# A change to a kernel

A Trainium2 kernel in Tile. Each change is traced through the code before it is run; then its result is given, and at the end why.

## The inputs

From the reference program:

~~~python
D_MODEL = 1024
BATCH = 1
SEQ = 128
DEPTH = 2
DEC_BATCH = 1
DEC_SEQ = 256
PAST_LEN = 128
GRID_W = 64
HEAD_DIM = 64
N_HEADS_A = 8
N_KV_A = 2
REP_A = N_HEADS_A // N_KV_A
N_HEADS_C = 4
SSM_WIDTH = 256
SSM_GROUP = 16
SSM_GROUPS = SSM_WIDTH // SSM_GROUP
SSM_STATE = 64
NA_WIN_R = 8
NA_WIN_C = 16
Q_BLOCK = 128
D_FF = -(-8 * D_MODEL // (3 * 256)) * 256
ROPE_THETA = 10000.0
ROT_HALF = HEAD_DIM // 2
ROT_FREQS = ROT_HALF // 2
WIDTH_A = N_HEADS_A * HEAD_DIM
KV_WIDTH_A = N_KV_A * HEAD_DIM
WIDTH_C = N_HEADS_C * HEAD_DIM
N_BRANCH = 3
IN_WIDTH = WIDTH_A + 2 * KV_WIDTH_A + SSM_WIDTH + 3 * WIDTH_C + N_BRANCH * D_MODEL
EPS = 1e-6
kernel_name = "hybrid_flow_backbone_ctx_prefix_step"
F32 = jnp.float32
~~~

The reference program's inputs, by name, type and shape:

~~~text
x_prompt: float32 [1, 128, 1024]
x_sample: float32 [1, 256, 1024]
c: float32 [1, 1024]
cache_ga_k: float32 [1, 2, 128, 2, 64]
cache_ga_v: float32 [1, 2, 128, 2, 64]
cache_na_k: float32 [1, 2, 128, 4, 64]
cache_na_v: float32 [1, 2, 128, 4, 64]
state_ssm: float32 [1, 2, 2, 2, 16, 64]
c_ctx: float32 [1024]
w_mod: float32 [2, 1024, 6144]
b_mod: float32 [2, 6144]
norm1_g: float32 [2, 1024]
w_in: float32 [2, 1024, 4864]
qn_g: float32 [2, 64]
kn_g: float32 [2, 64]
ssm_lam_re: float32 [2, 2, 16, 64]
ssm_lam_im: float32 [2, 2, 16, 64]
ssm_log_step: float32 [2, 2, 16]
ssm_b_re: float32 [2, 2, 16, 64, 16]
ssm_b_im: float32 [2, 2, 16, 64, 16]
ssm_c_re: float32 [2, 2, 16, 16, 64]
ssm_c_im: float32 [2, 2, 16, 16, 64]
ssm_d: float32 [2, 256]
ssm_w_glu: float32 [2, 256, 256]
na_bias: float32 [2, 4, 15, 31]
w_br_a: float32 [2, 512, 1024]
w_br_b: float32 [2, 256, 1024]
w_br_c: float32 [2, 256, 1024]
w_out: float32 [2, 1024, 1024]
norm2_g: float32 [2, 1024]
w_ffn_gu: float32 [2, 1024, 5632]
w_ffn_d: float32 [2, 2816, 1024]
final_g: float32 [1024]
~~~

## The kernel

This version passes the check below. Parts that the changes do not touch are left out, as marked.

~~~python
import math
from contextlib import ExitStack
import numpy as np
import concourse.bacc as bacc
import concourse.bass as bass
import concourse.tile as tile
from concourse import mybir
from concourse.bass_utils import run_bass_kernel_spmd
F32 = mybir.dt.float32
F32R = mybir.dt.float32r
I32 = mybir.dt.int32
AF = mybir.ActivationFunctionType
OP = mybir.AluOpType
AX = mybir.AxisListType
L = 2
D = 1024
KT = 8
T = 384
TP = 128
TS = 256
GRID_W = 64
HD = 64
PAST = 128
DFF = 2816
NF = DFF // 128
EPS = 1e-6
GROUPS = ((0, TP, 0), (TP, T, 1))
THIRDS = ((0, 8), (8, 15), (15, 22))
NPOS = 98
NCOL = 97
MASKED = -1e30
O_E, O_G, O_T, O_TAB = 0, 4096, 8192, 9216
O_U4, O_UD, O_Z, O_FREE = 12352, 13128, 14152, 14928
O_QG = 3456
O_KA, O_KC, O_QA, O_QC, O_VX, O_ATT = 4992, 6016, 7040, 8576, 9344, 9728
N_EARLY = (8, 11)
GATE_SLOTS = [O_FREE + T * i for i in range(11)] + [T * i for i in range(13)]
MOD_RAW = ((O_UD, O_FREE + 8 * T), (O_U4, O_U4 + 1024))
def rev(ap):
    n = ap.shape[-1]
    q = ap[:, n - 1:n]
    return bass.AP(tensor=q.tensor, offset=q.offset, ap=[list(q.ap[0]), [-1, n]])
class Net:
    def __init__(self, ctx, tc, a, o):
        self.ctx, self.tc, self.nc, self.a, self.o = ctx, tc, tc.nc, a, o
        pool = lambda n, b=1: ctx.enter_context(tc.tile_pool(name=n, bufs=b))
        psum = lambda n, b: ctx.enter_context(
            tc.tile_pool(name=n, bufs=b, space=bass.MemoryType.PSUM))
        self.const = pool("const")
        self.small = pool("small", 2)
        self.tmp = pool("tmp", 5)
        self.wraw = pool("wraw", 3)
        self.whi = pool("whi", 3)
# ... lines 54 to 59 left out
        self.ar = pool("arena").tile([128, 19152], F32, name="arena")
        qkv = self.qkv = pool("qkv").tile([128, 4608], F32, name="qkv")
# ... lines 62 to 64 left out
        self.pm = psum("pm", 2)
        self.pss = psum("pss", 4)
        self.pt = psum("pt", 2)
    def at(self, o, *dims):
        n = math.prod(dims)
        ap = self.ar[:, o:o + n]
        names = "abcd"[:len(dims)]
        if len(dims) > 1:
            ap = ap.rearrange(f"p ({' '.join(names)}) -> p {' '.join(names)}",
                              **{c: x for c, x in zip(names[1:], dims[1:])})
        return ap
    def acc(self, i=None):
        i = self.rot("acc", 6) if i is None else i
        if i in (3, 4):
            return self.pm.tile([128, 512], F32, name="pm")
        return self.pss.tile([128, 512], F32, name="ps")
    def fill(self, us):
        while us > 0 and self.filler is not None:
            c = next(self.filler, None)
            if c is None:
                self.filler = None
                return
            if c < 0:
                return
            us -= c
    def drain(self):
        while self.filler is not None:
            self.fill(1e9)
    def rot(self, key, n):
        i = self.rots.get(key, 0)
        self.rots[key] = i + 1
        return i % n
    def dump(self, name, ap):
        if name in self.o:
            self.nc.gpsimd.dma_start(self.o[name], ap)
    def wsplit(self, src, n=1024):
        nc = self.nc
        with self.tc.high_priority(offset=2000):
            raw = self.wraw.tile([128, 1024], F32, name="raw")
            self.weights = nc.sync.dma_start(raw[:, :n], src)
        with self.tc.high_priority(offset=self.ahead):
            hi = self.whi.tile([128, 1024], F32R, name="hi")
            nc.scalar.copy(hi[:, :n], raw[:, :n])
            lo = self.wlo.tile([128, 1024], F32R, name="lo")
            nc.vector.tensor_tensor(lo[:, :n], raw[:, :n], hi.bitcast(F32)[:, :n], op=OP.subtract)
        return hi, lo
    def mm3(self, ps, wh, wl, xh, xl, start, stop):
        mm = self.nc.tensor.matmul
        mm(ps, lhsT=wh, rhs=xh, start=start, stop=False)
        mm(ps, lhsT=wh, rhs=xl, start=False, stop=False)
        mm(ps, lhsT=wl, rhs=xh, start=False, stop=stop)
    def rsqrt(self, src, n, scale, eps):
        v = self.nc.vector
        x = self.small.tile([128, 32], F32, name="rs_x")[:, :n]
        h = self.small.tile([128, 32], F32, name="rs_h")[:, :n]
        t = self.small.tile([128, 32], F32, name="rs_t")[:, :n]
        yi = self.small.tile([128, 32], I32, name="rs_i")[:, :n]
        r = self.small.tile([128, 32], F32, name="rs_r")[:, :n]
        v.tensor_scalar(x, src, scale, eps, op0=OP.mult, op1=OP.add)
# ... lines 124 to 133 left out
    def load_consts(self):
        nc, a, c = self.nc, self.a, self.const
        self.cT = c.tile([128, KT, 2], F32, name="cT")
        with self.tc.high_priority(offset=4000):
            nc.sync.dma_start(self.cT.rearrange("p k g -> p (k g)"), a["cT"])
            self.xT = c.tile([128, KT, T], F32, name="xT")
# ... lines 140 to 142 left out
        self.s5lam = c.tile([128, 3, L, 16], F32, name="s5lam")
        nc.scalar.dma_start(self.s5lam.rearrange("p a l u -> p (a l u)"), a["s5lam"])
        self.ident = c.tile([128, 128], F32, name="ident")
        nc.gpsimd.dma_start(self.ident, a["ident"])
        self.sel = c.tile([128, 10], F32, name="sel")
        nc.gpsimd.dma_start(self.sel, a["sel"])
        self.gains = c.tile([128, 2 * L + 1, KT], F32, name="gains")
        nc.gpsimd.dma_start(self.gains.rearrange("p a k -> p (a k)"), a["gains"])
        self.bmod = c.tile([128, L, 48], F32, name="bmod")
        nc.gpsimd.dma_start(self.bmod.rearrange("p l m -> p (l m)"), a["bmod"])
        self.rope = c.tile([128, 2, 2, HD], F32, name="rope")
        nc.gpsimd.dma_start(self.rope.rearrange("p a t d -> p (a t d)"), a["rope"])
        self.ones = c.tile([128, 1], F32, name="ones")
        nc.vector.memset(self.ones, 1.0)
        self.mod = [c.tile([128, 48, 2], F32, name=f"mod{l}") for l in range(L)]
    def cond(self):
        nc = self.nc
        with self.tc.high_priority(offset=4000):
            t = self.small.tile([128, KT, 2], F32, name="ct")
            nc.scalar.activation(t, self.cT, AF.Tanh, scale=0.5)
            nc.vector.tensor_scalar(t, t, 1.0, 0.5, op0=OP.add, op1=OP.mult)
            self.cs = self.const.tile([128, KT, 2], F32, name="cs")
            nc.vector.tensor_tensor(self.cs, t, self.cT, op=OP.mult)
            self.cs0 = self.const.tile([128, 4, 32], F32, name="cs0")
            nc.vector.memset(self.cs0, 0.0)
            nc.vector.tensor_copy(self.cs0[:, :, 0:2], self.cs[:, 0:4])
    def modvec(self, l, s):
        nc = self.nc
        ps = self.pss.tile([128, 512], F32, name="ps")
        for k in range(KT):
            with self.tc.high_priority(offset=2000):
# ... lines 174 to 176 left out
                else:
                    raw = self.wraw.tile([128, 1024], F32, name="raw")
# ... lines 179 to 189 left out
        m4 = self.small.tile([128, 256], F32, name="m4", bufs=1)
# ... lines 191 to 193 left out
    def flush_mod(self):
# ... lines 195 to 199 left out
        pf = self.pt.tile([128, 512], F32, name="pt")
# ... lines 201 to 208 left out
    def mod_pieces(self, n):
        for _ in range(n):
            c = next(self.modq, None)
            if c is None:
                return
            yield c
    def mod_steps(self, n):
        for _ in self.mod_pieces(n):
            pass
    def section(self, l, i):
        return self.mod[l][:, i * KT:(i + 1) * KT, :]
    def norm_sum(self, k):
        nc = self.nc
        if k == 0:
            self.ssq = self.tmp.tile([128, T], F32, name="ssq", bufs=1)
            nc.scalar.activation(self.ssq, self.xT[:, 0, :], AF.Square)
        else:
            sq = self.tmp.tile([128, T], F32, name="tp")
            nc.scalar.activation(sq, self.xT[:, k, :], AF.Square)
            nc.vector.tensor_tensor(self.ssq, self.ssq, sq, op=OP.add)
    def norm_rs(self):
        nc = self.nc
        ps = self.pt.tile([128, 512], F32, name="pt")
        for t in range(3):
            nc.tensor.matmul(ps[:, t:t + 1], lhsT=self.ssq[:, t * 128:(t + 1) * 128],
                             rhs=self.ones, start=True, stop=True)
        return self.rsqrt(ps[:, 0:3], 3, 1.0 / D, EPS)
    def norm_bc(self, r, pool=None):
        pool = pool or self.pt
        bc = pool.tile([128, 512], F32, name="pm" if pool is self.pm else "pt")
        for t in range(3):
            self.nc.tensor.matmul(bc[:, t * 128:(t + 1) * 128],
                                  lhsT=r[:, t:t + 1].to_broadcast([128, 128]),
                                  rhs=self.ident, start=True, stop=True)
        return bc
    def scale_gain(self, l, which):
        am = self.small.tile([128, KT, 2], F32, name="am")
        self.nc.vector.scalar_tensor_tensor(
            am, self.section(l, 3 * which + 1), 1.0,
            self.gains[:, 2 * l + which, :, None].to_broadcast([128, KT, 2]),
            op0=OP.add, op1=OP.mult)
        return am
    def shift(self, l, which, k, tt, hh, hl):
        nc = self.nc
        sh = self.section(l, 3 * which)
        for c0, c1, g in GROUPS:
            self.hh_last = nc.scalar.activation(hh[:, k, c0:c1], tt[:, c0:c1], AF.Identity,
                                                bias=sh[:, k, g:g + 1])
        for c0, c1, g in GROUPS:
            self.shifted = nc.vector.scalar_tensor_tensor(hl[:, k, c0:c1], tt[:, c0:c1], sh[:, k, g:g + 1],
                                           hh.bitcast(F32)[:, k, c0:c1],
                                           op0=OP.add, op1=OP.subtract)
    def modulate(self, l, which, bc):
# ... lines 262 to 264 left out
        hh = self.hp.tile([128, KT, T], F32R, name="hh")
        hl = self.hp.tile([128, KT, T], F32R, name="hl")
        for k in range(KT):
            tt = self.tmp.tile([128, T], F32, name="tp")
# ... lines 269 to 274 left out
    def prep_step(self):
        if self.prep_left > 0:
            self.prep_left -= 1
            next(self.preps)
    def norm_mod(self, l, which):
        for _ in range(4):
            next(self.preps)
        r = self.norm_rs()
        for _ in self.preps:
            pass
        bc = self.norm_bc(r)
        self.flush_mod()
        with self.tc.high_priority(offset=150):
            return self.modulate(l, which, bc)
    def scaled_start(self, l):
        nc = self.nc
        self.am = self.scale_gain(l, 1)
        sh = self.section(l, 3)
        self.xh = self.actp.tile([128, KT, T + 2], F32R, name="ah")
        self.xl = self.actp.tile([128, KT, T + 2], F32R, name="al")
        nc.scalar.copy(self.xh[:, :, T:], sh)
        nc.vector.tensor_tensor(self.xl[:, :, T:], sh, self.xh.bitcast(F32)[:, :, T:],
                                op=OP.subtract)
    def scaled(self, k):
        nc = self.nc
        for c0, c1, g in GROUPS:
            nc.scalar.activation(self.xh[:, k, c0:c1], self.xT[:, k, c0:c1], AF.Copy,
                                 scale=self.am[:, k, g:g + 1])
        for c0, c1, g in GROUPS:
            nc.vector.scalar_tensor_tensor(self.xl[:, k, c0:c1], self.xT[:, k, c0:c1],
                                           self.am[:, k, g:g + 1],
                                           self.xh.bitcast(F32)[:, k, c0:c1],
                                           op0=OP.mult, op1=OP.subtract)
    def mod_col(self, d):
        nc = self.nc
        ps = self.pt.tile([128, 512], F32, name="pt")
# ... lines 311 to 322 left out
    def mod_row(self, d, ps, m4, bc):
# ... lines 324 to 331 left out
        am = self.small.tile([128, 2], F32, name="am1")
        nc.vector.tensor_scalar(am, mod[:, 1], 1.0, self.gains[:, 0, d:d + 1],
                                op0=OP.add, op1=OP.mult)
        tt = self.tmp.tile([128, T], F32, name="tp")
# ... lines 336 to 339 left out
    def tok_mms(self, ps, k, hi, lo, c, w):
        for t in range(3):
            ts = slice(t * 128, (t + 1) * 128)
            for i, (h, x) in enumerate(((self.hh, hi), (self.hh, lo), (self.hl, hi))):
                self.nc.tensor.matmul(ps[t][:, :w], lhsT=h[:, k, ts], rhs=x[:, c:c + w],
                                      start=k == 0 and i == 0, stop=k == KT - 1 and i == 2)
    def first(self, prep):
        nc = self.nc
        self.ahead = 2000
        self.hh = self.hp.tile([128, KT, T], F32R, name="hh")
        self.hl = self.hp.tile([128, KT, T], F32R, name="hl")
        with self.tc.high_priority(offset=1000):
# ... lines 352 to 355 left out
        with self.tc.high_priority(offset=1000):
            pb = self.norm_bc(r)
            bc = self.tmp.tile([128, T], F32, name="ssq", bufs=1)
# ... lines 359 to 362 left out
        ps = {n: [self.acc(3 * (n == 0) + t) for t in range(3)] for n in (1, 0)}
# ... lines 364 to 412 left out
    def u_transpose(self, t, h):
# ... lines 414 to 423 left out
        ps = self.pt.tile([128, 4, 128], F32, name="pt")
# ... lines 425 to 434 left out
    def exp_exact(self, pool, dst, src, n):
        v = self.nc.vector
        x = pool.tile([128, n], F32, name="ee_x", bufs=1)
        k = pool.tile([128, n], F32, name="ee_k", bufs=1)
        q = pool.tile([128, n], F32, name="ee_q", bufs=1)
        ki = pool.tile([128, n], I32, name="ee_i", bufs=1)
# ... lines 441 to 452 left out
    def s5_lambda(self, pool):
# ... lines 454 to 457 left out
        lr, li, ls = lam[:, 0], lam[:, 1], lam[:, 2]
        mk = lambda nm: pool.tile([128, n], F32, name="sl_" + nm, bufs=1)
        kp = lambda nm: self.const.tile([128, L, 16], F32, name="s5_" + nm)
# ... lines 461 to 464 left out
        st, mag, th, k, r, r2, sn, cn, t1, t2 = [mk(s) for s in
                                                ("st", "mag", "th", "k", "r", "r2", "sn", "cn",
                                                 "t1", "t2")]
# ... lines 468 to 508 left out
        for l in range(L):
            s3 = sn[:, l * 16:(l + 1) * 16]
            v.tensor_copy(self.phi[:, l, 0:8], s3[:, 0:8])
            v.tensor_scalar(self.phi[:, l, 8:16], s3[:, 8:16], -1.0, None, op0=OP.mult)
    def cmul(self, e, tmp, dr, di, ar, ai, br, bi, n, neg=False):
        t = [tmp[:, i, :, :n] for i in range(4)]
        e.tensor_tensor(t[0], ar, br, op=OP.mult)
        e.tensor_tensor(t[1], ai, bi, op=OP.mult)
        e.tensor_tensor(t[2], ai, br, op=OP.mult)
        e.tensor_tensor(t[3], ar, bi, op=OP.mult)
        e.tensor_tensor(dr, t[0], t[1], op=OP.add if neg else OP.subtract)
        e.tensor_tensor(di, t[2], t[3], op=OP.subtract if neg else OP.add)
# ... lines 521 to 548 left out
    def s5_prep(self, l):
        nc, a = self.nc, self.a
        v = nc.vector
        s5d = self.small.tile([128, 8], F32, name="s5d", bufs=1)
        nc.scalar.dma_start(s5d, a["s5d"][l])
        self.h0 = self.small.tile([128, 2, 16], F32, name="h0", bufs=1)
        nc.scalar.dma_start(self.h0.rearrange("p r u -> p (r u)"), a["s5h0"][l])
        E = self.E = self.at(O_E, 16, 2, 128).rearrange("p u r (a b) -> p u r a b", b=32)
        G = self.G = self.at(O_G, 16, 2, 128)
        TT = self.TT = self.at(O_T, 8, 4, 32)
# ... lines 559 to 561 left out
        for d in range(2):
# ... lines 563 to 568 left out
            GN = G[:, us].rearrange("p u r (a b) -> p u r a b", b=32)
# ... lines 570 to 589 left out
            kp = self.pt.tile([128, 16, 32], F32, name="pt")[:, 0:8]
# ... lines 591 to 605 left out
            for u in range(0, 8, 2):
                ps = self.pt.tile([128, 4, 128], F32, name="pt")
# ... lines 608 to 616 left out
    def s5_scan(self, l, pool):
# ... lines 618 to 620 left out
        so = self.small.tile([128, 2, 16], F32, name="so", bufs=1)
        z = self.at(O_Z, 8, NCOL)
        tt = lambda d, x, y, op: v.tensor_tensor(d, x, y, op=op)
        mk = lambda nm, b=1: pool.tile([128, 4, NPOS], F32, name=nm, bufs=b)
        def bmm(h, d):
            br = self.pss.tile([128, 4, 128], F32, name="ps")
            bi = self.pss.tile([128, 4, 128], F32, name="ps")
            for i in range(4):
                for r, b in ((0, br), (1, bi)):
                    nc.tensor.matmul(b[:, i, 0:NCOL], lhsT=G[:, 8 * d + 4 * h + i, r, :],
                                     rhs=u4[:, 4 * h + i, :], start=True, stop=True)
            return br, bi
        todo = [(0, 1), (1, 0), (1, 1)]
        bq = [bmm(0, 0)]
        for h in range(2):
            H = {}
            for d in range(2):
# ... lines 638 to 654 left out
                tt(gr[:, :, off:off + NCOL], tn[0], tn[1], OP.add)
                tt(gi[:, :, off:off + NCOL], tn[2], tn[3], OP.subtract)
                dc = mk("s_dc")
                v.tensor_copy(dc, self.dec[:, l, us, None].to_broadcast([128, 4, NPOS]))
                h0r, h0i = self.h0[:, 0, us, None], self.h0[:, 1, us, None]
                if d == 0:
# ... lines 661 to 665 left out
                else:
# ... lines 667 to 672 left out
                    tt(gr[:, :, 97:98], q[0], q[1], OP.add)
                    tt(gi[:, :, 97:98], q[2], q[3], OP.subtract)
                    v.memset(dc[:, :, 97:98], 0.0)
                    v.memset(dc[:, :, 32:33], 0.0)
# ... lines 677 to 686 left out
                tt(t[3], gr, sn, OP.mult)
                tt(gr, t[0], t[1], OP.subtract)
                tt(gi, t[2], t[3], OP.add)
                pos = 32 if d == 0 else 0
                nc.scalar.copy(so[:, 0, us], gr[:, :, pos])
                nc.scalar.copy(so[:, 1, us], gi[:, :, pos])
                H[d] = (gr, gi)
                self.fill(8)
            self.fill(8)
            yp = self.pt.tile([128, 4, 128], F32, name="pt")
            for i in range(4):
                p = 4 * h + i
                mm = nc.tensor.matmul
                y = yp[:, i, 0:NCOL]
                mm(y, lhsT=TT[:, p].rearrange("p a b -> p (a b)"), rhs=u4[:, p, :],
                   start=True, stop=False)
                for d in range(2):
                    for r in range(2):
# ... lines 705 to 707 left out
            w = pool.tile([128, 4, NCOL], F32, name="s_w")
            nc.scalar.activation(w, y, AF.Square)
            v.tensor_scalar(w, w, 0.044715, 1.0, op0=OP.mult, op1=OP.add)
            tt(w, w, y, OP.mult)
            nc.scalar.activation(w, w, AF.Tanh, scale=math.sqrt(2.0 / math.pi))
            v.scalar_tensor_tensor(z[:, 4 * h:4 * h + 4], w, 1.0, y, op0=OP.add, op1=OP.mult)
        nc.gpsimd.dma_start(self.o["ssm"][l], so.rearrange("p r u -> p (r u)"))
    def s5_glu(self, l):
        nc = self.nc
        hi, lo = self.wsplit(self.a["wglu"][l], 512)
# ... lines 718 to 722 left out
        for q in range(4):
            for i in range(4):
                dst = yf[32 * q:32 * q + 32, :, i::4]
                src = z[32 * i:32 * i + 32, q::4, :]
                if eng % 2:
                    nc.scalar.activation(dst, src, AF.Copy, scale=0.5)
                else:
                    v.tensor_scalar(dst, src, 0.5, None, op0=OP.mult)
# ... lines 731 to 735 left out
        yhf = fl(self.ohl[0].bitcast(F32))
        nc.scalar.copy(yh, yf)
        tt(yl, yf, yhf, OP.subtract)
        self.fill(4)
        for m in range(2):
            ps = self.pt.tile([128, 512], F32, name="pt")
            for k in range(2):
                ws = slice(k * 256 + m * 128, k * 256 + m * 128 + 128)
                self.mm3(ps[:, 0:4 * NCOL], hi[:, ws], lo[:, ws], yh[:, k], yl[:, k], k == 0, k == 1)
            th = self.at(O_U4 + 8 * NCOL + 4 * NCOL * m, 4 * NCOL)
            nc.scalar.activation(th, ps[:, 0:4 * NCOL], AF.Tanh, scale=0.5)
            ob = self.tmp.tile([128, T], F32, name="tp")
            for (c0, c1, _), s0 in zip(GROUPS, (0, 132)):
                n = c1 - c0
                v.scalar_tensor_tensor(ob[:, c0:c1], th[:, s0:s0 + n], 1.0, yf[:, m, s0:s0 + n],
                                       op0=OP.add, op1=OP.mult)
            nc.scalar.activation(self.oh[:, 4 + m, :], ob, AF.Copy, scale=0.5)
            v.scalar_tensor_tensor(self.ol[:, 4 + m, :], ob, 0.5, self.oh.bitcast(F32)[:, 4 + m, :],
                                   op0=OP.mult, op1=OP.subtract)
    def att_prep_c(self, l):
        nc, a = self.nc, self.a
        self.KC = self.at(O_KC, 2, 512)
        self.QC = self.at(O_QC, 2, T)
        self.vx = (self.at(O_VX, 128), self.at(O_VX + 128, 256))
        nc.gpsimd.dma_start(self.KC[:, :, 128:256], a["kctxC"][l])
        nc.gpsimd.dma_start(self.vx[0], a["vctx"][l, :, 0:128])
        nc.gpsimd.dma_start(self.vx[1], a["vctx"][l, :, 128:384])
        for t in range(3):
            tk = slice(t * 128, (t + 1) * 128)
            ko = (0, 256, 384)[t]
            ps = self.pt.tile([128, 4, 128], F32, name="pt")
            for i in range(4):
                nc.tensor.transpose(ps[:, i, :], self.rc[t][:, i * 128:(i + 1) * 128], self.ident)
            nc.scalar.copy(self.QC[:, :, tk], ps[:, 0:2, :])
            nc.scalar.copy(self.KC[:, :, ko:ko + 128], ps[:, 2:4, :])
            self.fill(1)
    def att_prep(self, l):
        nc, a = self.nc, self.a
        v = nc.vector
        qg = self.at(O_QG, 10, HD)
        src = a["qkg"]
        nc.gpsimd.dma_start(qg.rearrange("p h d -> p (h d)"),
                            bass.AP(tensor=src.tensor, offset=src.offset + l * 640,
                                    ap=[[0, 128], [1, 640]]))
        self.KA = self.at(O_KA, 2, 512)
        self.QA = self.at(O_QA, 4, T)
        nc.gpsimd.dma_start(self.KA[:, :, 128:256], a["kctxA"][l])
        ss = self.small.tile([128, 30], F32, name="a_ss")
        for t in range(3):
            sq = self.at(O_ATT + 3840 + 640 * (t % 2), 10, HD)
            nc.scalar.activation(sq.rearrange("p h d -> p (h d)"), self.rq[t], AF.Square)
            v.tensor_reduce(ss[:, t * 10:(t + 1) * 10], sq, axis=AX.X, op=OP.add)
        r = self.rsqrt(ss, 30, 1.0 / HD, EPS)
        tt = lambda d, x, y, op: v.tensor_tensor(d, x, y, op=op)
        for t in range(3):
            x = self.rq[t].rearrange("p (h d) -> p h d", d=HD)
            qn = self.at(O_QG + 640, 12, HD)
            kd = qn[:, 8:12].rearrange("p (g c) d -> p g c d", c=2)
            dup = lambda ap: ap[:, :, None, :].to_broadcast([128, 2, 2, HD])
            t0 = self.at(O_ATT + 3840, 10, HD)
            tt(t0, x, r[:, t * 10:(t + 1) * 10, None].to_broadcast([128, 10, HD]), OP.mult)
            if t == 0:
                tt(qn[:, 0:8], t0[:, 0:8], qg[:, 0:8], OP.mult)
                tt(kd, dup(t0[:, 8:10]), dup(qg[:, 8:10]), OP.mult)
                nc.gpsimd.dma_start(self.o["ga_k"][l], qn[:, 8:12:2, :])
            else:
                tt(t0, t0, qg, OP.mult)
                t1 = self.at(O_ATT + 4480, 10, HD)
                rc, rs = self.rope[:, 0, t - 1], self.rope[:, 1, t - 1]
                t05 = t0.rearrange("p h (x f e) -> p h x f e", x=2, f=2)
                t15 = t1.rearrange("p h (x f e) -> p h x f e", x=2, f=2)
                rs4 = rs.rearrange("p (x f e) -> p x f e", x=2, f=2)
                for f in range(2):
                    tt(t15[:, :, :, f, :], t05[:, :, :, 1 - f, :],
                       rs4[:, None, :, f, :].to_broadcast([128, 10, 2, 16]), OP.mult)
                tt(t0, t0, rc[:, None, :].to_broadcast([128, 10, HD]), OP.mult)
                tt(qn[:, 0:8], t0[:, 0:8], t1[:, 0:8], OP.add)
                tt(kd, dup(t0[:, 8:10]), dup(t1[:, 8:10]), OP.add)
            qf = qn.rearrange("p h d -> p (h d)")
            yield
            tk = slice(t * 128, (t + 1) * 128)
            ko = (0, 256, 384)[t]
            kk = slice(ko, ko + 128)
            ps = self.pt.tile([128, 4, 128], F32, name="pt")
            for i in range(4):
                nc.tensor.transpose(ps[:, i, :], qf[:, i * 128:(i + 1) * 128], self.ident)
            nc.scalar.copy(self.QA[:, :, tk], ps)
            ps = self.pt.tile([128, 4, 128], F32, name="pt")
            for i in range(2):
                nc.tensor.transpose(ps[:, i, :], qf[:, 512 + i * 128:640 + i * 128], self.ident)
            nc.scalar.copy(self.KA[:, :, kk], ps[:, 0:2, :])
            yield
    def att_units(self, l, branch):
        nh = 8 if branch == 0 else 4
        out = []
        for t in range(3):
            prs = [[list(range(0, nh, 2)), list(range(1, nh, 2))]] if t == 0 else \
                [[[h], [h + 1]] for h in range(0, nh, 2)]
            st = {"l": l, "br": branch, "t": t, "nh": nh, "left": len(prs)}
            out += [[dict(st=st, heads=un) for un in pr] for pr in prs]
        return out
    def att_qk(self, pair):
        nc = self.nc
        st = pair[0]["st"]
        t, br = st["t"], st["br"]
        Q, K = (self.QA, self.KA) if br == 0 else (self.QC, self.KC)
        k0, n = (0, 128) if t == 0 else (128, 384)
        nb = len(pair[0]["heads"])
        for u in pair:
            S = self.pss.tile([128, 512], F32, name="ps")
            u["S"] = S[:, 0:nb * n].rearrange("p (a b) -> p a b", b=n)
        for i in range(nb):
            for u in pair:
                h = u["heads"][i]
                hb = slice((h % 2) * 64, (h % 2) * 64 + 64)
                ks = h // 4 if br == 0 else h // 2
                nc.tensor.matmul(u["S"][:, i, :], lhsT=Q[hb, h // 2, t * 128:(t + 1) * 128],
                                 rhs=K[hb, ks, k0:k0 + n], start=True, stop=True)
    def att_soft(self, u):
        nc = self.nc
        v = nc.vector
        st = u["st"]
        t, br, l = st["t"], st["br"], st["l"]
        if "ls" not in st:
            st["ls"] = self.small.tile([128, 8], F32, name="a_l")
        nb = len(u["heads"])
        n = 128 if t == 0 else 384
        mx = self.small.tile([128, 4], F32, name="a_mx", bufs=4)
        S, sc = u["S"], 0.125
        P = u["P"] = self.at(O_ATT + 512 * self.rot("P", 4), nb, n)
        if t and br:
            h = u["heads"][0]
            if h % 2 == 0:
                self.bt = self.at(O_ATT + 2560, 2, 384)
                nc.scalar.dma_start(self.bt.rearrange("p a b -> p (a b)"),
                                    self.a["nab"][l, t - 1, h // 2])
            v.scalar_tensor_tensor(P[:, 0], S[:, 0], 0.125, self.bt[:, h % 2],
                                   op0=OP.mult, op1=OP.add)
            S, sc = P, 1.0
        v.tensor_reduce(mx[:, 0:nb], S, axis=AX.X, op=OP.max)
        v.tensor_scalar(mx[:, 0:nb], mx[:, 0:nb], -sc, None, op0=OP.mult)
        for i, h in enumerate(u["heads"]):
            nc.scalar.activation(P[:, i, :], S[:, i, :], AF.Exp, scale=sc,
                                 bias=mx[:, i:i + 1], accum_out=st["ls"][:, h:h + 1])
    def att_tr(self, u):
        nc = self.nc
        f = u["P"].rearrange("p a b -> p (a b)")
        nb = f.shape[1] // 128
        pp = self.pt.tile([128, 4, 128], F32, name="pt")
        for i in range(nb):
            nc.tensor.transpose(pp[:, i, :], f[:, i * 128:(i + 1) * 128], self.ident)
        i = self.rot("PT", 4)
        PT = self.at(O_ATT + 2048, 512) if i == 3 else self.rc[i]
        PT = u["PT"] = PT[:, 0:nb * 128].rearrange("p (a b) -> p a b", b=128)
        if u["heads"][0] % 2:
            nc.scalar.copy(PT, pp[:, 0:nb])
        else:
            nc.vector.tensor_copy(PT, pp[:, 0:nb])
    def att_pv(self, pair):
        nc = self.nc
        st = pair[0]["st"]
        t, br = st["t"], st["br"]
        if "O" not in st:
            st["O"] = self.pm.tile([128, 8, HD], F32, name="pm")
        O = st["O"]
        def vals(h, blk):
            c = (h // 4 if br == 0 else h) * HD
            if blk is None:
                return self.vx[br][:, c:c + HD]
            c += 128 * br
            return self.v[:, blk, c:c + HD]
        for u in pair:
            for i, h in enumerate(u["heads"]):
                blks = (0,) if t == 0 else (None, 1, 2)
                for j, blk in enumerate(blks):
                    nc.tensor.matmul(O[:, h, :], lhsT=u["PT"][:, i + j, :], rhs=vals(h, blk),
                                     start=j == 0, stop=j == len(blks) - 1)
        st["left"] -= 1
        if st["left"] == 0:
            nh = st["nh"]
            rl = self.small.tile([128, 8], F32, name="a_rl")
            nc.vector.reciprocal(rl[:, 0:nh], st["ls"][:, 0:nh])
            Os = st["Os"] = self.at(O_ATT + 3328, 8, HD)
            nc.vector.tensor_tensor(Os[:, 0:nh], O[:, 0:nh],
                                    rl[:, 0:nh, None].to_broadcast([128, nh, HD]), op=OP.mult)
    def att_fin(self, st):
        nc = self.nc
        nh, t = st["nh"], st["t"]
        of = st["Os"].rearrange("p h d -> p (h d)")
        ps = self.pt.tile([128, 4, 128], F32, name="pt")
        for i in range(nh // 2):
            nc.tensor.transpose(ps[:, i, :], of[:, i * 128:(i + 1) * 128], self.ident)
        k0 = 6 * st["br"]
        ks = slice(k0, k0 + nh // 2)
        tk = slice(t * 128, (t + 1) * 128)
        nc.scalar.copy(self.oh[:, ks, tk], ps[:, 0:nh // 2])
        nc.vector.tensor_tensor(self.ol[:, ks, tk], ps[:, 0:nh // 2],
                                self.oh.bitcast(F32)[:, ks, tk], op=OP.subtract)
    def attention(self, pairs, per, hooks={}, gen=None):
        n = len(pairs)
        fin, done = [], []
        for i in range(n + 2):
            if i < n:
                self.att_qk(pairs[i])
                for u in pairs[i]:
                    self.att_soft(u)
            self.fill(per / 2)
            if 1 <= i <= n:
                for u in pairs[i - 1]:
                    self.att_tr(u)
            self.fill(per / 2)
            for st in fin:
                self.att_fin(st)
            fin, done = done, []
            if i >= 2:
                self.att_pv(pairs[i - 2])
                st = pairs[i - 2][0]["st"]
                if st["left"] == 0:
                    done.append(st)
            for _ in range(hooks.get(i, 0)):
                next(gen, None)
        self.fill(per)
        for st in fin + done:
            self.att_fin(st)
    def gate_units(self, l, hh, hl):
        nc = self.nc
        self.gt = {}
        for m in range(KT):
            for b in range(3):
                while 3 * m + b >= N_EARLY[l] and not self.early_over:
                    yield -1
                hi, lo = self.wsplit(self.a["wg"][l, 3 * m + b])
                ps = self.pm.tile([128, 512], F32, name="pm")
                for k in range(KT):
                    ws = slice(k * 128, (k + 1) * 128)
                    self.mm3(ps[:, :T], hi[:, ws], lo[:, ws], hh[:, k], hl[:, k], k == 0, k == KT - 1)
                    if l == 0 and k % 2 and 12 * m + 4 * b + k // 2 < 32:
                        yield from self.mod_pieces(1)
                    if k < KT - 1:
                        yield 0.48
                g = self.at(GATE_SLOTS[3 * m + b], T)
                nc.scalar.activation(g, ps[:, :T], AF.Tanh, scale=0.5)
                self.gt[m, b] = g
                yield 0.48
                if self.early_over:
                    yield -1
        for mp in range(0, KT, 2):
            while not self.c_over:
                yield -1
            hi, lo = self.wsplit(self.a["wbc"][l, mp // 2])
            for m in range(2):
                for b in (1, 2):
                    ps = self.pm.tile([128, 512], F32, name="pm")
                    for k in range(2):
                        ws = slice((4 * m + 2 * b - 2 + k) * 128, (4 * m + 2 * b - 1 + k) * 128)
                        self.mm3(ps[:, :T], hi[:, ws], lo[:, ws], self.oh[:, 2 + 2 * b + k],
                                 self.ol[:, 2 + 2 * b + k], k == 0, k == 1)
                        if k == 0:
                            yield 0.48
                    g = self.gt[mp + m, b]
                    nc.vector.scalar_tensor_tensor(g, g, 1.0, ps[:, :T], op0=OP.add, op1=OP.mult)
                    yield 0.48
                    yield -1
                g1, g2 = self.gt[mp + m, 1], self.gt[mp + m, 2]
                nc.vector.tensor_tensor(g1, g1, g2, op=OP.add)
    def merge(self, l):
        nc = self.nc
        v = nc.vector
        mh = self.hp.tile([128, KT, T], F32R, name="hh")
        ml = self.hp.tile([128, KT, T], F32R, name="hl")
        for m in range(KT):
# ... lines 1007 to 1009 left out
            for k in range(4):
                ws = slice((4 * (m % 2) + k) * 128, (4 * (m % 2) + k + 1) * 128)
                self.mm3(ps[:, :T], hi[:, ws], lo[:, ws], self.oh[:, k], self.ol[:, k], k == 0, k == 3)
            t = self.tmp.tile([128, T], F32, name="tp")
            v.scalar_tensor_tensor(t, self.gt[m, 0], 1.0, ps[:, :T], op0=OP.add, op1=OP.mult)
            v.tensor_tensor(t, t, self.gt[m, 1], op=OP.add)
            nc.scalar.activation(mh[:, m, :], t, AF.Copy, scale=0.5)
            v.scalar_tensor_tensor(ml[:, m, :], t, 0.5, mh.bitcast(F32)[:, m, :],
                                   op0=OP.mult, op1=OP.subtract)
        return mh, ml
    def residual(self, l, ps, m, sec):
        gt = self.section(l, sec)
        for c0, c1, g in GROUPS:
            self.res_last = self.nc.vector.scalar_tensor_tensor(self.xT[:, m, c0:c1], ps[:, c0:c1],
                                                gt[:, m, g:g + 1], self.xT[:, m, c0:c1],
                                                op0=OP.mult, op1=OP.add)
    def out_proj(self, l, mh, ml):
        self.scaled_start(l)
        for m in range(KT):
            hi, lo = self.wsplit(self.a["wo"][l, m])
            ps = self.acc()
            for k in range(KT):
                ws = slice(k * 128, (k + 1) * 128)
                self.mm3(ps[:, :T], hi[:, ws], lo[:, ws], mh[:, k], ml[:, k], k == 0, k == KT - 1)
            if l == 0:
# ... lines 1035 to 1038 left out
    def ffn(self, l):
# ... lines 1040 to 1043 left out
        def tiles(group, mid={}):
            ws = [self.wsplit(self.a["wgu"][l, f, s]) for f, s in group]
            ps = [self.acc() for _ in group]
            for k in range(KT):
                if k in mid:
                    mid[k]()
                c = slice(k * 128, (k + 1) * 128)
                for (hi, lo), p in zip(ws, ps):
                    self.mm3(p[:, :T + 2], hi[:, c], lo[:, c], xh[:, k], xl[:, k],
                             k == 0, k == KT - 1)
            pg.update(zip(group, ps))
        def bcast():
            bc = self.norm_bc(self.rstd)
            self.bcs = self.tmp.tile([128, T], F32, name="ssq", bufs=1)
            nc.scalar.copy(self.bcs, bc[:, :T])
        tiles([(0, 0), (0, 1), (1, 0)],
              {2: lambda: setattr(self, "rstd", self.norm_rs()), 5: bcast, 7: self.flush_mod})
        bcs = self.bcs
        for third, (f0, f1) in enumerate(THIRDS):
            ah = self.hp.tile([128, KT, T], F32R, name="hh")
            al = self.hp.tile([128, KT, T], F32R, name="hl")
            for f in range(f0, f1):
                for s in range(2):
                    if (f, s) not in pg:
                        tiles([(f, s)])
                if l == 0:
                    self.mod_steps(2 if f < 18 else 1)
                self.prep_step()
                bias = self.small.tile([128, 2, 2], F32, name="fb")
                for s in range(2):
                    nc.scalar.copy(bias[:, s], pg[f, s][:, T:T + 2])
                sg = self.tmp.tile([128, T], F32, name="tp")
                up = self.tmp.tile([128, T], F32, name="tp")
                v.tensor_tensor(sg, pg[f, 0][:, :T], bcs, op=OP.mult)
                v.tensor_tensor(up, pg[f, 1][:, :T], bcs, op=OP.mult)
                for c0, c1, g in GROUPS:
                    nc.scalar.activation(sg[:, c0:c1], sg[:, c0:c1], AF.Silu, bias=bias[:, 0, g:g + 1])
                for c0, c1, g in GROUPS:
                    v.scalar_tensor_tensor(sg[:, c0:c1], up[:, c0:c1], bias[:, 1, g:g + 1],
                                           sg[:, c0:c1], op0=OP.add, op1=OP.mult)
                i = f - f0
                nc.scalar.copy(ah[:, i, :], sg)
                v.tensor_tensor(al[:, i, :], sg, ah.bitcast(F32)[:, i, :], op=OP.subtract)
            n = f1 - f0
            down = []
            def part(m, hi, lo, ps, k0, k1):
                for k in range(k0, k1):
                    ws = slice(k * 128, (k + 1) * 128)
                    self.mm3(ps[:, :T], hi[:, ws], lo[:, ws], ah[:, k], al[:, k], k == 0, k == n - 1)
            for m in range(KT):
                hi, lo = self.wsplit(self.a["wd"][l, third, m, :, 0:n * 128], n * 128)
                down.append((m, hi, lo, self.acc()))
                if m < 2:
                    part(*down[-1], 0, n - 1)
# ... lines 1098 to 1106 left out
    def final(self):
        nc = self.nc
        bc = self.norm_bc(self.norm_rs())
        for k in range(KT):
            y = self.tmp.tile([128, T], F32, name="tp")
            nc.vector.scalar_tensor_tensor(y, self.xT[:, k, :], self.gains[:, 2 * L, k:k + 1],
                                           bc[:, :T], op0=OP.mult, op1=OP.mult)
            nc.sync.dma_start(self.o["yT"][:, k], y)
    def dyn(self, name):
        return self.tc.tile_pool(name=name, bufs=1, reuse_waits="tile")
    def prep(self, l):
        yield from self.s5_table(l)
        yield from self.s5_prep(l)
    def run(self):
        tc = self.tc
        self.load_consts()
        with tc.manual_schedule(engines={mybir.EngineType.PE}):
            self.body()
    def body(self):
# ... lines 1126 to 1133 left out
        for l in range(L):
# ... lines 1135 to 1157 left out
            with self.dyn(f"act_{l}") as p:
                self.actp = p
                self.ohl = [p.tile([128, 8, T + 2], F32R, name=n) for n in ("ah", "al")]
# ... lines 1161 to 1179 left out
def build(tc, a, o):
    with ExitStack() as ctx:
        Net(ctx, tc, a, o).run()
OUTS = dict(yT=[128, KT, T], ga_k=[L, 128, 128], ga_v=[L, 128, 128], na_k=[L, 128, 256],
            na_v=[L, 128, 256], ssm=[L, 128, 32])
def chunks(w, n):
    k, m = w.shape
    return w.reshape(k // 128, 128, m // n, n).transpose(2, 1, 0, 3).reshape(m // n, 128, -1)
def layout(x_prompt, x_sample, c, cache_ga_k, cache_ga_v, cache_na_k, cache_na_v, state_ssm, c_ctx,
# ... lines 1189 to 1191 left out
    A = np.ascontiguousarray
# ... lines 1193 to 1240 left out
    d["qkg"] = A(np.concatenate([np.tile(qn_g, (1, 8)), np.tile(kn_g, (1, 2))], 1))
# ... lines 1242 to 1258 left out
    nb = np.take(flat, idx.reshape(-1), axis=2).reshape(L, 4, TS, TS)
    nb = np.concatenate([np.zeros((L, 4, TS, PAST), np.float32), nb], -1)
    d["nab"] = A(nb.reshape(L, 2, 2, 2, 128, 384).transpose(0, 3, 1, 4, 2, 5).reshape(L, 2, 2, 128, 768))
    pu = lambda z: z.reshape(L, 2, 8, 2, 64).transpose(3, 4, 0, 1, 2).reshape(128, L, 16)
    st = np.broadcast_to(ssm_log_step[..., None], ssm_lam_re.shape)
    d["s5lam"] = A(np.stack([pu(ssm_lam_re), pu(ssm_lam_im), pu(st)], 1).reshape(128, -1))
    def blockdiag(re, im):
        out = np.zeros((L, 2, 64, 2, 2, 8, 2, 16), np.float32)
        for i, z in enumerate((re, im)):
            zz = z.reshape(L, 2, 8, 2, 64, 16).transpose(0, 3, 4, 1, 2, 5)
            for g in range(2):
                out[:, g, :, i, :, :, g, :] = zz[:, g]
        return np.ascontiguousarray(out.transpose(0, 4, 1, 2, 3, 5, 6, 7)).reshape(L, 2, 128, 512)
    d["s5b"] = blockdiag(ssm_b_re, ssm_b_im)
    d["s5c"] = blockdiag(ssm_c_re.transpose(0, 1, 2, 4, 3), ssm_c_im.transpose(0, 1, 2, 4, 3))
    d["s5d"] = A(np.tile(ssm_d.reshape(L, 8, 32).transpose(0, 2, 1), (1, 4, 1)))
# ... lines 1275 to 1277 left out
def unlayout(r):
    y = r["yT"].transpose(2, 1, 0).reshape(T, D)
    ssm = r["ssm"].reshape(L, 2, 64, 2, 2, 8).transpose(0, 4, 3, 5, 1, 2).reshape(1, L, 2, 2, 16, 64)
    A = np.ascontiguousarray
    return (A(y[None, :TP]), A(y[None, TP:]),
            r["ga_k"].reshape(1, L, TP, 2, HD), r["ga_v"].reshape(1, L, TP, 2, HD),
            r["na_k"].reshape(1, L, TP, 4, HD), r["na_v"].reshape(1, L, TP, 4, HD), A(ssm))
def kernel(**inputs):
    ins = layout(**{k: np.asarray(v) for k, v in inputs.items()})
    nc = bacc.Bacc("TRN2", target_bir_lowering=False, num_devices=1)
    a = {k: nc.dram_tensor(k, v.shape, mybir.dt.from_np(v.dtype), kind="ExternalInput").ap()
         for k, v in ins.items()}
    o = {k: nc.dram_tensor(k, s, F32, kind="ExternalOutput").ap() for k, s in OUTS.items()}
    with tile.TileContext(nc) as tc:
        build(tc, a, o)
    r = run_bass_kernel_spmd(nc, [ins], core_ids=[0]).results[0]
    return unlayout({k: np.asarray(r[k]) for k in OUTS})
~~~

## The check

Each version is built for the chip and then run in the instruction-level simulator with its race detector on. The run must end, and the outputs must be finite and agree with the reference within bounds. A version can fail by a data race, a semaphore race, a deadlock, NaN or inf, wrong values, a read of memory that it has not written, or a refusal by the build. The simulator fills memory that was never written with NaN and refuses most reads of bytes that still belong to an earlier tile. Tile gives a tile its slot at its first write; tiles of one tag take their slots in the order in which the code first writes them, while other ready work may be reordered; a deadlock over slots is found when the kernel is built. The race detector takes semaphore waits and drains, with what follows from them, as order. Queue order serves between TensorE's matmuls and transposes, except in the row-tile case below; on another engine it does not order a compute instruction's write after an earlier compute instruction's read, whatever the distance. It also counts as data races, when nothing orders them, two engines on one PSUM bank and 32-partition quadrant, reads included; two matmuls from different row tiles of one tiling mode into one bank and quadrant; and two Pool instructions in which different Q7 cores both read or both write the same 16 partitions, the cores being counted from each operand's start partition. A wait on an engine's compute instruction covers its earlier compute instructions. Most reads of SBUF or PSUM bytes last written under another tensor's name are refused, padding included.

## Change 1, to the kernel above

~~~diff
--- before.py
+++ after.py
@@ -847,7 +847,7 @@
         for i in range(nb):
             for u in pair:
                 h = u["heads"][i]
-                hb = slice((h % 2) * 64, (h % 2) * 64 + 64)
+                hb = self.half(h)
                 ks = h // 4 if br == 0 else h // 2
                 nc.tensor.matmul(u["S"][:, i, :], lhsT=Q[hb, h // 2, t * 128:(t + 1) * 128],
                                  rhs=K[hb, ks, k0:k0 + n], start=True, stop=True)
@@ -896,41 +896,41 @@
         st = pair[0]["st"]
         t, br = st["t"], st["br"]
         if "O" not in st:
-            st["O"] = self.pm.tile([128, 8, HD], F32, name="pm")
-        O = st["O"]
-        def vals(h, blk):
-            c = (h // 4 if br == 0 else h) * HD
-            if blk is None:
-                return self.vx[br][:, c:c + HD]
-            c += 128 * br
-            return self.v[:, blk, c:c + HD]
-        for u in pair:
-            for i, h in enumerate(u["heads"]):
-                blks = (0,) if t == 0 else (None, 1, 2)
-                for j, blk in enumerate(blks):
-                    nc.tensor.matmul(O[:, h, :], lhsT=u["PT"][:, i + j, :], rhs=vals(h, blk),
-                                     start=j == 0, stop=j == len(blks) - 1)
+            st["O"] = self.pm.tile([128, 4, 128], F32, name="pm")
+        blks = (0,) if t == 0 else (None, 1, 2)
+        for i in range(len(pair[0]["heads"])):
+            for j, blk in enumerate(blks):
+                for u in pair:
+                    h = u["heads"][i]
+                    c = (h // 4 if br == 0 else h) * HD
+                    v = self.vx[br] if blk is None else self.v[:, blk, 128 * br:]
+                    nc.tensor.matmul(st["O"][self.half(h), h // 2, :], lhsT=v[:, c:c + HD],
+                                     rhs=u["PT"][:, i + j, :], start=j == 0,
+                                     stop=j == len(blks) - 1)
         st["left"] -= 1
         if st["left"] == 0:
-            nh = st["nh"]
-            rl = self.small.tile([128, 8], F32, name="a_rl")
-            nc.vector.reciprocal(rl[:, 0:nh], st["ls"][:, 0:nh])
-            Os = st["Os"] = self.at(O_ATT + 3328, 8, HD)
-            nc.vector.tensor_tensor(Os[:, 0:nh], O[:, 0:nh],
-                                    rl[:, 0:nh, None].to_broadcast([128, nh, HD]), op=OP.mult)
+            rl = st["rl"] = self.small.tile([128, 8], F32, name="a_rl")
+            nc.vector.reciprocal(rl[:, 0:st["nh"]], st["ls"][:, 0:st["nh"]])
+    def half(self, h):
+        return slice((h % 2) * 64, (h % 2) * 64 + 64)
     def att_fin(self, st):
         nc = self.nc
         nh, t = st["nh"], st["t"]
-        of = st["Os"].rearrange("p h d -> p (h d)")
         ps = self.pt.tile([128, 4, 128], F32, name="pt")
-        for i in range(nh // 2):
-            nc.tensor.transpose(ps[:, i, :], of[:, i * 128:(i + 1) * 128], self.ident)
+        for h in range(nh):
+            nc.tensor.matmul(ps[self.half(h), h // 2, :],
+                             lhsT=st["rl"][:, h:h + 1].to_broadcast([128, HD]), rhs=self.ident,
+                             start=True, stop=True)
+        n = nh // 2
+        of = self.at(O_ATT + 3328, 4, 128)[:, 0:n]
+        nc.scalar.copy(of, ps[:, 0:n])
+        nc.vector.tensor_tensor(of, st["O"][:, 0:n], of, op=OP.mult)
         k0 = 6 * st["br"]
-        ks = slice(k0, k0 + nh // 2)
+        ks = slice(k0, k0 + n)
         tk = slice(t * 128, (t + 1) * 128)
-        nc.scalar.copy(self.oh[:, ks, tk], ps[:, 0:nh // 2])
-        nc.vector.tensor_tensor(self.ol[:, ks, tk], ps[:, 0:nh // 2],
-                                self.oh.bitcast(F32)[:, ks, tk], op=OP.subtract)
+        nc.scalar.copy(self.oh[:, ks, tk], of)
+        nc.vector.tensor_tensor(self.ol[:, ks, tk], of, self.oh.bitcast(F32)[:, ks, tk],
+                                op=OP.subtract)
     def attention(self, pairs, per, hooks={}, gen=None):
         n = len(pairs)
         fin, done = [], []
~~~

### Trace

1. The hunks, in order.
 - `att_qk`: `hb` now comes from `self.half(h)`, with the same values as before.
 - `att_pv`: `st["O"]` becomes a `pm` tile of [128, 4, 128] (2 KiB, one bank). The matmul operands swap, giving an output of 64 partitions by 128 columns. The loops become i, j, u. The division into `Os` goes away, and `rl` is kept in `st`.
 - `half`: a new method.
 - `att_fin`: the transposes become broadcast matmuls of `rl` into a `pt` tile. `of` sits in the arena at `O_ATT + 3328`. `st["O"]` is now read here, and `oh`/`ol` are written from `of`.

2. Does `half` keep the operands legal? Head 0 gives 0:64, head 1 gives 64:128 and head 7 gives 64:128. It is a method of `Net`, so the call in `att_qk` resolves to the same slice. Closed.

3. Are the matmul shapes right? `lhsT=v[:, c:c + HD]` is [128 keys, 64] and `rhs=u["PT"][:, i + j, :]` is [128 keys, 128 queries], so `lhsT.T @ rhs` is [64, 128]. It lands at `st["O"][self.half(h), h // 2, :]`, a start partition of 0 or 64. With t = 0 and br = 0, i runs 0..3 and j is 0, so the PT index is 0..3 of 4. With t = 1, i is 0 and j runs 0..2, so the index is 0..2 of 3. For br = 1, `self.v[:, blk, 128 * br:]` followed by `c` names the same columns as the old `c += 128 * br`. Shapes and values hold.

4. Do interleaved groups clear each other's bits? For t = 1, pair ([0], [1]), the order is h0 j0 start, h1 j0 start, h0 j1, h1 j1, h0 j2, h1 j2. The Trainium skill's PSUM page says that a start clears the whole bank only over the quadrants written. Head 0 writes quadrants 0 and 1, head 1 writes 2 and 3, so neither clears the other. The next pair (h2, h3) starts after the first pair's groups have ended, and clearing bits leaves data in place. Both matmuls use all 128 rows and differ only in column tile, so the row-tile rule is not touched. Clean.

5. Is `att_fin` right numerically? `lhsT=st["rl"][:, h:h + 1].to_broadcast([128, HD])` against `ident` gives, at every output row, `rl[n, h]` for query n. `of` becomes the reciprocal per query, then `tensor_tensor(of, st["O"][:, 0:n], of)` scales it. One operand is PSUM and one is SBUF, which is legal for VectorE. Row `(h % 2) * 64 + d`, slot `h // 2`, is what the old transposes of [128, 128] blocks gave. For br = 1, n = 2 and only slots 0 and 1 were written. The arena range is 512 floats, the old `Os` range. Values hold.

6. Is `rl` still alive? `a_rl` has the `small` pool's 2 slots. It is made when `left` reaches 0 and read in `att_fin`. The first state ends at i = 2 and its `att_fin` is at i = 4 (step 7). For branch C, state t = 1 has two pairs, at i = 3 and 4, and `att_fin` for t = 0 precedes the `att_pv` of i = 4. Two slots suffice.

7. How long does `st["O"]` now hold its `pm` slot? The old code read O last in `att_pv`, in the VectorE division right after the last matmul. Now the last reader is in `att_fin`. In `attention`, each trip runs `for st in fin: att_fin`, then `fin, done = done, []`, then `att_pv`, then `done.append(st)`.
 - i = 2: `att_pv(pairs[0])` writes O of t = 0 (call it O0). `left` is 1 for t = 0, so it goes to 0 and st0 enters `done`.
 - i = 3: two fills run, `fin` is empty, then `fin = [st0]`. `att_pv(pairs[1])` first writes O of t = 1 (O1).
 - i = 4: two fills run, then `att_fin(st0)`.
 So O0 stays live from i = 2 until after the fills of i = 4, and O1 begins at i = 3.

8. What else takes `pm`? `self.pm = psum("pm", 2)` has two slots. `gate_units` takes `ps = self.pm.tile([128, 512], F32, name="pm")` with the same tag, and holds it over eight `mm3` steps with `yield 0.48` between them. Its `wbc` part takes one likewise, over two. Each `self.fill(per / 2)` in `attention` advances that generator.

9. Run the slots, with gate tile Ga in the fills of i = 3. O0 holds one slot and Ga the other.
 - If Ga is left open when the fill budget ends, O1 at the end of i = 3 needs a third slot. Ga's remaining matmuls come in the fills of i = 4, after O1's matmuls in the code. O0's release waits for `att_fin(st0)`, later still.
 - If Ga is finished by then, its slot passes to O1. The fills of i = 4 then open the next gate tile Gb while O0 and O1 hold both slots. O1 needs later `att_pv` calls (t = 1 has 4 pairs in branch 0, 2 in branch 1). O0 needs `att_fin(st0)`, whose broadcast matmuls stand after Gb's.

10. Could the scheduler move `att_fin`'s matmuls ahead? `run` wraps the body in `tc.manual_schedule(engines={mybir.EngineType.PE})`, so TensorE follows the code's order. The blocked first matmul of O1 or Gb therefore stands in front of the `pt` matmuls that let `scalar.copy` and `tensor_tensor` free O0. The VectorE read of O0 needs `of`, which needs those matmuls. The cycle closes: slot, then TensorE order, then O0's reader, then slot.

11. Is a filler present in these trips? `body` is left out in part, so the exact `per` and the filler's position are unseen. The printed lines suggest it is: `N_EARLY = (8, 11)` of 24 gates leaves 16 or 13 for after `early_over`. The `wbc` units wait for `c_over` and need `self.oh` of branch C, so they belong to a later attention. `yield -1` only ends one fill; the next begins another tile. With no filler, O0 and O1 alone would fit.

12. Ranking: arithmetic, quadrants and ranges all close. The longer life of O in a two-slot tag shared with the gate tiles does not. The build's slot allocation should find a wait that nothing can satisfy, whichever way the fill budget splits the gates. The forecast is a deadlock, resting on a filler being active during attention.

Verdict before the run: it deadlocks (chance of passing: 10 in 100).

### Result

The version deadlocked.

~~~text
DeadlockException: Deadlock detected!
Tile ah_3479 (needed by I-3481, InstTensorCopy from kernel.py::295) is waiting for a slot of tag 'ah' (without tag= or offset=, a tile's tag is its name) of pool 'act_0' (bufs=1); all of that tag's slots are held by ah_1970.
Tile hi_2593 (needed by I-2594, InstTensorCopy from kernel.py::107) is waiting for a slot of tag 'hi' (without tag= or offset=, a tile's tag is its name) of pool 'whi' (bufs=3); all of that tag's slots are held by hi_2409, hi_2485, hi_2534.
Tile pm_2413 (needed by I-2414, InstMatmult from kernel.py::113) is waiting for a slot of tag 'pm' (without tag= or offset=, a tile's tag is its name) of pool 'pm' (bufs=2); all of that tag's slots are held by pm_2303, pm_2385.
Tile raw_2758 (needed by I-2759, InstDMACopy from kernel.py::104) is waiting for a slot of tag 'raw' (without tag= or offset=, a tile's tag is its name) of pool 'wraw' (bufs=3); all of that tag's slots are held by raw_2591, raw_2657, raw_2702.
Tile a_rl_2579 (needed by I-2580, InstReciprocal from kernel.py::913) is waiting for a slot of tag 'a_rl' (without tag= or offset=, a tile's tag is its name) of pool 'small' (bufs=2); all of that tag's slots are held by a_rl_2308, a_rl_2464.
If the tiles on a line above must be live at the same time, raise bufs= for their tag or give some of them another tag.
  line 1291, in kernel: with tile.TileContext(nc) as tc:
~~~

## Trying a fix

Steps 7, 9 and 10 found it, in step 9's second split. `pm_2303` is O0, written just before `a_rl_2308`; `pm_2385` is likely O1, and `pm_2413`, from `mm3`, the gate tile. O must leave PSUM in `att_pv`; the broadcast can scale the copy later.

~~~diff
--- before.py
+++ after.py
@@ -912,4 +912,7 @@
             rl = st["rl"] = self.small.tile([128, 8], F32, name="a_rl")
             nc.vector.reciprocal(rl[:, 0:st["nh"]], st["ls"][:, 0:st["nh"]])
+            n = st["nh"] // 2
+            of = st["Os"] = self.at(O_ATT + 3328, 4, 128)[:, 0:n]
+            nc.scalar.copy(of, st["O"][:, 0:n])
     def half(self, h):
         return slice((h % 2) * 64, (h % 2) * 64 + 64)
@@ -923,7 +926,6 @@
                              start=True, stop=True)
         n = nh // 2
-        of = self.at(O_ATT + 3328, 4, 128)[:, 0:n]
-        nc.scalar.copy(of, ps[:, 0:n])
-        nc.vector.tensor_tensor(of, st["O"][:, 0:n], of, op=OP.mult)
+        of = st["Os"]
+        nc.vector.tensor_tensor(of, of, ps[:, 0:n], op=OP.mult)
         k0 = 6 * st["br"]
         ks = slice(k0, k0 + n)
~~~

O's last reader is again in `att_pv`, so its `pm` slot no longer waits for `att_fin`'s matmuls. The 512 floats at `O_ATT + 3328` now live from one to the other, as the old `Os` did, and each `att_fin` precedes the next state's last `att_pv`. `a_rl` keeps two slots, enough for that order. The remaining risk is a fault in the swapped matmuls or the broadcast that the deadlock hid; it seems small. Chance of passing: 88 in 100.

The patched version passed the check.

The run confirms that copying O in `att_pv` cures the deadlock and that no fault behind it fails the check; the patched version was not run on a chip. The swapped matmuls and the broadcast stay, and no tile is added. Change 1 copied the broadcast out of PSUM in `att_fin` and read O there; the patch copies O in `att_pv`, and the multiply in `att_fin` reads the broadcast from PSUM. "O must leave PSUM in `att_pv`" is too strong: finishing a state before the next `fill` would also free the slot in time. `pm_2385` as O1 was marked likely.

## Why change 1 failed

The deciding rule comes from `manual_schedule` in the code: TensorE keeps code order, so a matmul waiting for a slot stops every later one, those that would free the slot included. The original kernel also delayed `att_fin`, but by then it read only `Os` in the arena. The division in `att_pv` had freed O with no TensorE work in between.

On a chip. The build stops while the instructions are being ordered, so no program exists and nothing reaches a chip.

The trace in hindsight. The forecast of the trace was right. Steps 7 to 10 decided it, and they hold: O lives over the fills of trip 4, the gate tiles share its two slots, and TensorE follows code order. Step 9's second course is the one reported. Step 6 counts two `a_rl` slots as enough in code order. The patched version passes with those two, so the reported `a_rl` wait followed from the stuck matmul. Step 11 rested on left-out lines of `body`; the message settles that a weight matmul using `pm` competed with the attention tiles. The patched version keeps the swapped operands and half-bank groups of steps 3 and 4, which supports their closing.

To carry over. When a change moves the last reader of a PSUM tile behind later TensorE work, count every tile of that tag opened in between, including those from interleaved generators. If TensorE keeps code order, check that no matmul waiting for a slot stands before the matmuls that would release one.
